# A change to a kernel

A Trainium2 kernel in Tile. Each change is traced through the code before it is run; then its result is given, and at the end why.

## The inputs

From the reference program:

~~~python
D_MODEL = 1024
BATCH = 1
SEQ = 1024
DEPTH = 2
SSD_HEAD_DIM = 64
SSD_WIDTH = D_MODEL
SSD_HEADS = SSD_WIDTH // SSD_HEAD_DIM
SSD_GROUPS = 4
SSD_STATE = 128
SSD_CONV = 4
SSD_CHUNK = 128
SSD_CONV_CH = SSD_WIDTH + 2 * SSD_GROUPS * SSD_STATE
DA_QK_DIM = 64
DA_V_DIM = 128
DA_HEADS = D_MODEL // DA_V_DIM
DA_QK_WIDTH = DA_HEADS * 2 * DA_QK_DIM
DA_WIDTH = DA_HEADS * DA_V_DIM
Q_BLOCK = 128
REL_BUCKETS = 32
REL_MAX_DIST = 128
EVEN_SPLITS = (SSD_WIDTH, SSD_CONV_CH, SSD_HEADS, DA_QK_WIDTH, DA_QK_WIDTH, DA_WIDTH, DA_WIDTH)
EVEN_IN = sum(EVEN_SPLITS)
EVEN_MIX = SSD_WIDTH + DA_WIDTH
HG_HEAD_DIM = 128
HG_WIDTH = 2 * D_MODEL
HG_HEADS = HG_WIDTH // HG_HEAD_DIM
HG_CHUNK = 16
ODD_IN = 4 * HG_WIDTH
N_EVEN = (DEPTH + 1) // 2
N_ODD = DEPTH // 2
EPS = 1e-6
kernel_name = "ssd_diffattn_hgrn2_hybrid"
_first_inputs = setup_inputs
_narrow_inputs = setup_inputs
~~~

The reference program's inputs, by name, type and shape:

~~~text
x: float32 [1, 1024, 1024]
norm_w: float32 [2, 1024]
final_norm_w: float32 [1024]
rel_bias: float32 [32, 8]
even_w_in: float32 [1, 1024, 7184]
even_w_out: float32 [1, 2048, 1024]
conv_w: float32 [1, 4, 2048]
conv_b: float32 [1, 2048]
dt_bias: float32 [1, 16]
A_log: float32 [1, 16]
D_skip: float32 [1, 16]
ssd_norm_w: float32 [1, 1024]
lambda_q1: float32 [1, 64]
lambda_k1: float32 [1, 64]
lambda_q2: float32 [1, 64]
lambda_k2: float32 [1, 64]
subln_w: float32 [1, 128]
odd_w_in: float32 [1, 1024, 8192]
odd_w_out: float32 [1, 2048, 1024]
hgrn_lower_bounds: float32 [2, 2048]
hgrn_norm_w: float32 [1, 128]
~~~

## The kernel

This version passes the check below.

~~~python
import math
from contextlib import ExitStack
import numpy as np
import concourse.bass as bass
import concourse.tile as tile
from concourse import mybir
from concourse._compat import with_exitstack
F32 = mybir.dt.float32
F32R = mybir.dt.float32r
U8 = mybir.dt.uint8
AF = mybir.ActivationFunctionType
ALU = mybir.AluOpType
PSUM = bass.MemoryType.PSUM
DRAM = bass.MemoryType.DRAM
P = 128
L = 1024
D = 1024
NT = L // P
KT = D // P
EPS = 1e-6
NEG = -1.0e30
WB = 256
Z0, X0, B0, C0, DT0 = 0, 1024, 2048, 2560, 3072
AQ0, AK0, AV0, AG0 = 3088, 4112, 5136, 6160
HQ0, HF0, HI0, HG0 = 0, 2048, 4096, 6144
LAM_INIT = 0.8 - 0.6 * math.exp(-0.3 * 0)
def host_consts():
    c = {}
    c["ident"] = np.eye(P, dtype=np.float32)
    c["triu"] = np.triu(np.ones((P, P), np.float32))
    m = np.arange(384)
    rel = 255 - m
    n = np.maximum(rel, 0)
    large = 16 + (np.log(np.maximum(n, 1).astype(np.float32) / np.float32(16))
                  / np.float32(math.log(8.0)) * np.float32(16)).astype(np.int32)
    bucket = np.where(n < 16, n, np.minimum(large, 31))
    oh = np.zeros((33, 384), np.float32)
    oh[bucket, m] = (rel >= 0).astype(np.float32)
    oh[32] = np.where(rel < 0, NEG, 0.0)
    c["onehot"] = oh
    s = (np.arange(P) % 32)[:, None]
    reg = []
    for h, lo, hi in ((1, 0, 1), (2, 0, 2), (4, 2, 4), (4, 0, 2), (8, 0, 8), (16, 8, 16), (16, 0, 8)):
        seg, j = np.meshgrid(np.arange(16 // h), np.arange(h), indexing="ij")
        t = (seg * 2 * h + h + j).reshape(1, -1)
        o = s % (2 * h)
        reg.append(np.tile((s // (2 * h) == t // (2 * h)) & (o >= lo) & (o < hi), (1, NT)))
    c["lvmask"] = np.concatenate(reg, axis=1).astype(np.float32)
    c["dgmask"] = np.tile(s == np.arange(32)[None, :], (1, NT)).astype(np.float32)
    return c
SLOTS = {
    "u": (4096, 16), "w_hi": (8192, 2), "w_lo": (8192, 2), "w_raw": (4096, 2),
    "A": (4096, 11), "V": (4096, 4), "G": (4096, 2), "p0": (4096, 2), "p1": (4096, 1),
    "wT": (4096, 1), "bt": (4096, 1), "o": (2048, 2), "ey": (2048, 1), "th": (2048, 1),
    "cm": (1024, 1), "junk": (512, 1), "ph": (1024, 2),
}
BANKS = {"pj": (1, 2), "s1": (1, 2), "big": (2, 2)}
def bc(ap, shape):
    return ap.broadcast_to(shape)
class Net:
    def __init__(self, ctx, tc, a):
        self.tc, self.nc, self.a = tc, tc.nc, a
        nc = self.nc
        self.const = ctx.enter_context(tc.tile_pool(name="const", bufs=1))
        self.dram = ctx.enter_context(tc.tile_pool(name="dram", bufs=1, space=DRAM))
        self.sb = ctx.enter_context(tc.tile_pool(name="sb", bufs=1))
        self.sm = ctx.enter_context(tc.tile_pool(name="sm", bufs=4))
        self.pp = ctx.enter_context(tc.tile_pool(name="pp", bufs=1, space=PSUM))
        self.wspecs, self.wtiles, self.wpos = [], {}, 0
        self.mhalf = self.const.tile([P, 16], F32, name="mhalf")
        nc.gpsimd.memset(self.mhalf, -0.5)
        self.ident = self.const.tile([P, P], F32, name="ident")
        nc.sync.dma_start(self.ident, a["ident"])
    def t(self, tag, shape, dt=F32):
        assert int(np.prod(shape[1:])) * (1 if dt == U8 else 4) <= SLOTS[tag][0], (tag, shape)
        return self.sb.tile(list(shape), dt, name=tag, tag=tag, bufs=SLOTS[tag][1])
    def ps(self, tag, shape=None):
        n, b = BANKS[tag]
        return self.pp.tile(shape or [P, n * 512], F32, name=tag, tag=tag, bufs=b)
    def _wprep(self, i):
        if i >= len(self.wspecs) or i in self.wtiles:
            return
        nc = self.nc
        src, row0, cols = self.wspecs[i]
        hi = self.t("w_hi", [P, KT, WB], F32R)
        lo = self.t("w_lo", [P, KT, WB], F32R)
        for q in range(2):
            raw = self.t("w_raw", [P, KT // 2, WB])
            k0 = q * (KT // 2)
            o = 0
            for c0, n in cols:
                nc.sync.dma_start(
                    raw[:, :, o:o + n],
                    src[row0 + k0 * P:row0 + (k0 + KT // 2) * P, c0:c0 + n].rearrange(
                        "(k p) n -> p k n", p=P))
                o += n
            hq, lq = hi[:, k0:k0 + KT // 2, :], lo[:, k0:k0 + KT // 2, :]
            if True:
                nc.scalar.copy(hq, raw)
                nc.vector.tensor_tensor(lq, raw, hq.bitcast(F32), op=ALU.subtract)
        self.wtiles[i] = (hi, lo)
    def wnext(self):
        i = self.wpos
        self.wpos += 1
        self._wprep(i)
        self._wprep(i + 1)
        return self.wtiles[i]
    def rstd(self, dst, ss, scale, eps):
        nc = self.nc
        n = ss.shape[-1]
        t = self.sm.tile([P, 16], F32, name="rs_t", bufs=2)
        nc.vector.tensor_scalar(t[:, :n], ss, scale, eps, op0=ALU.mult, op1=ALU.add)
        nc.gpsimd.tensor_tensor(dst, t[:, :n], self.mhalf[:, :n], op=ALU.pow)
    def alloc_u(self):
        return ([self.t("u", [P, L], F32R) for _ in range(KT)],
                [self.t("u", [P, L], F32R) for _ in range(KT)])
    def u_block(self, u, k, hf, blocks, wcol):
        nc = self.nc
        pt = self.ps("s1")
        for j in range(4):
            nc.tensor.transpose(out=pt[:, j * P:(j + 1) * P], in_=blocks[j], identity=self.ident)
        sl = slice(hf * 512, hf * 512 + 512)
        nc.scalar.activation(u[0][k][:, sl], pt, AF.Identity, scale=wcol)
        nc.vector.scalar_tensor_tensor(u[1][k][:, sl], pt, wcol, u[0][k][:, sl].bitcast(F32),
                                       op0=ALU.mult, op1=ALU.subtract)
    def mm_cm(self, out, w, mt, u, hf):
        nc = self.nc
        (wh, wl), (uh, ul) = w, u
        sl = slice(hf * 512, hf * 512 + 512)
        ms = slice(mt * P, mt * P + P)
        n = 0
        for k in range(KT):
            for ww, uu in ((wh, uh), (wh, ul), (wl, uh)):
                nc.tensor.matmul(out, lhsT=ww[:, k, ms], rhs=uu[k][:, sl],
                                 start=(n == 0), stop=(n == 3 * KT - 1))
                n += 1
    def mm_tm(self, out, w, uh, ul):
        nc = self.nc
        wh, wl = w
        n = 0
        for k in range(KT):
            for uu, ww in ((uh, wh), (uh, wl), (ul, wh)):
                nc.tensor.matmul(out, lhsT=uu[k], rhs=ww[:, k, :],
                                 start=(n == 0), stop=(n == 3 * KT - 1))
                n += 1
    def proj_v(self, u):
        nc = self.nc
        w = self.wnext()
        vs = []
        for q in range(2):
            v = self.t("V", [P, 4, WB])
            for j2 in range(2):
                pj = self.ps("pj")
                for j in range(2):
                    sl = slice((q * 4 + j2 * 2 + j) * P, (q * 4 + j2 * 2 + j + 1) * P)
                    self.mm_tm(pj[:, j * WB:j * WB + WB], w, [x[:, sl] for x in u[0]], [x[:, sl] for x in u[1]])
                with self.tc.high_priority(200):
                    nc.scalar.copy(v[:, 2 * j2:2 * j2 + 2, :], pj.rearrange("p (t n) -> p t n", n=WB))
            vs.append(v)
        return lambda c, hh: vs[c // 4][:, c % 4, hh * P:hh * P + P]
    def proj_gate(self, u, tags):
        nc = self.nc
        w = self.wnext()
        gs = []
        for mt in range(2):
            g = self.t(tags[mt], [P, L])
            for hf in range(2):
                sl = slice(hf * 512, hf * 512 + 512)
                pj = self.ps("pj")
                self.mm_cm(pj, w, mt, u, hf)
                self.silu2(g[:, sl], pj)
            gs.append(g)
        return gs
    def silu2(self, out, pj, view=lambda z: z):
        nc = self.nc
        th = self.t("th", [P, 512])
        with self.tc.high_priority(200):
            nc.scalar.activation(th, pj, AF.Tanh, scale=0.5)
            nc.vector.scalar_tensor_tensor(out, view(th), 1.0, view(pj), op0=ALU.add, op1=ALU.mult)
def setup_rows(S):
    nc, a, const = S.nc, S.a, S.const
    S.triu = const.tile([P, P], F32, name="triu")
    nc.sync.dma_start(S.triu, a["triu"])
    S.ones = const.tile([P, P], F32, name="ones")
    nc.gpsimd.memset(S.ones, 1.0)
    plan = [("norm_w", a["norm_w"].rearrange("l (k p) -> (l k) p", p=P), 16),
            ("ssd_norm_w", a["ssd_norm_w"].rearrange("o (k p) -> (o k) p", p=P), 8),
            ("conv_b", a["conv_b"].rearrange("o (k p) -> (o k) p", p=P), 16),
            ("subln_w", a["subln_w"], 1),
            ("hgrn_norm_w", a["hgrn_norm_w"], 1),
            ("lb", a["hgrn_lower_bounds"].rearrange("l (k p) -> (l k) p", p=P), 32)]
    n = sum(x[2] for x in plan)
    rows = S.t("wT", [P, 2, P])
    o, at = 0, {}
    for name, ap, k in plan:
        nc.sync.dma_start(rows[o:o + k, 0, :], ap)
        at[name] = slice(o, o + k)
        o += k
    nc.sync.dma_start(rows[0:64, 1, :], a["conv_w"].rearrange("o w (k p) -> (o w k) p", p=P))
    pt = S.ps("s1")
    nc.tensor.transpose(out=pt[:, :n], in_=rows[:n, 0, :], identity=S.ident[:n, :n])
    nc.tensor.transpose(out=pt[:, P:P + 64], in_=rows[0:64, 1, :], identity=S.ident[:64, :64])
    cols = const.tile([P, n], F32, name="cols")
    nc.vector.tensor_copy(cols, pt[:, :n])
    S.norm_c = cols[:, at["norm_w"]]
    S.ssdw = cols[:, at["ssd_norm_w"]]
    S.cols, S.at = cols, at
    S.convw = const.tile([P, 4, 16], F32, name="convw")
    nc.vector.tensor_scalar(S.convw.rearrange("p w k -> p (w k)"), pt[:, P:P + 64], 0.5, None,
                            op0=ALU.mult)
    S.convb = const.tile([P, 16], F32, name="convb")
    nc.vector.tensor_scalar(S.convb, cols[:, at["conv_b"]], 0.5, None, op0=ALU.mult)
def setup_rest(S):
    nc, a, const = S.nc, S.a, S.const
    cols, at = S.cols, S.at
    S.dcol = const.tile([P, 8], F32, name="dcol")
    for hh in range(2):
        nc.gpsimd.dma_start(S.dcol[64 * hh:64 * hh + 64], bc(a["D_skip"][:, hh::2], [64, 8]))
    S.subw = const.tile([P, 1], F32, name="subw")
    nc.vector.tensor_scalar(S.subw, cols[:, at["subln_w"]], 0.5 * (1.0 - LAM_INIT), None, op0=ALU.mult)
    S.hgw = const.tile([P, 1], F32, name="hgw")
    nc.vector.tensor_scalar(S.hgw, cols[:, at["hgrn_norm_w"]], 0.25, None, op0=ALU.mult)
    lb = cols[:, at["lb"]]
    b0, b1 = lb[:, 0:16], lb[:, 16:32]
    pk = S.t("bt", [P, 1024])
    t = pk[:, 0:128].rearrange("p (a b) -> p a b", b=16)
    nc.vector.tensor_tensor(t[:, 0], b0, b1, op=ALU.max)
    nc.vector.tensor_tensor(t[:, 1], b0, t[:, 0], op=ALU.subtract)
    nc.vector.tensor_tensor(t[:, 2], b1, t[:, 0], op=ALU.subtract)
    nc.scalar.activation(t[:, 1:3], t[:, 1:3], AF.Exp)
    nc.vector.tensor_tensor(t[:, 3], t[:, 1], t[:, 2], op=ALU.add)
    nc.vector.reciprocal(t[:, 4], t[:, 3])
    nc.vector.tensor_tensor(t[:, 1], t[:, 1], t[:, 4], op=ALU.mult)
    nc.vector.tensor_tensor(t[:, 2], t[:, 2], t[:, 4], op=ALU.mult)
    nc.vector.tensor_tensor(t[:, 5], t[:, 1], t[:, 2], op=ALU.add)
    nc.vector.tensor_tensor(t[:, 5], t[:, 5], t[:, 1], op=ALU.subtract)
    S.fB = const.tile([P, 16], F32, name="fB")
    S.fA = const.tile([P, 16], F32, name="fA")
    S.fN = const.tile([P, 16], F32, name="fN")
    nc.vector.tensor_scalar(S.fB, t[:, 5], -0.5, 0.5, op0=ALU.mult, op1=ALU.add)
    nc.vector.tensor_scalar(S.fA, t[:, 5], 0.5, 0.5, op0=ALU.mult, op1=ALU.add)
    nc.vector.tensor_scalar(S.fN, t[:, 5], 0.5, -0.5, op0=ALU.mult, op1=ALU.add)
    lq = pk[:, 128:384].rearrange("p (a b) -> p a b", b=64)
    for i, nm in enumerate(("lambda_q1", "lambda_k1", "lambda_q2", "lambda_k2")):
        nc.gpsimd.dma_start(lq[:, i, :], bc(a[nm], [P, 64]))
    ls = pk[:, 512:514]
    for i in range(2):
        pr = pk[:, 384 + 64 * i:448 + 64 * i]
        nc.vector.tensor_tensor(pr, lq[:, 2 * i], lq[:, 2 * i + 1], op=ALU.mult)
        nc.vector.tensor_reduce(ls[:, i:i + 1], pr, axis=mybir.AxisListType.X, op=ALU.add)
    nc.scalar.activation(ls, ls, AF.Exp)
    S.nlam = const.tile([P, 1], F32, name="nlam")
    nc.vector.tensor_tensor(S.nlam, ls[:, 1:2], ls[:, 0:1], op=ALU.subtract)
    nc.vector.tensor_scalar(S.nlam, S.nlam, -LAM_INIT, None, op0=ALU.add)
    S.far = const.tile([P, 8], F32, name="far")
    nc.gpsimd.dma_start(S.far, bc(a["rel_bias"][31:32, :], [P, 8]))
    S.tz_d = S.dram.tile([8, P * 384], F32, name="tz_d")
    relb = S.t("G", [33, 8])
    nc.gpsimd.memset(relb[32:33], 1.0)
    nc.gpsimd.dma_start(relb[0:32], a["rel_bias"])
    oh = S.t("G", [33, 384])
    nc.gpsimd.dma_start(oh, a["onehot"])
    pe = S.ps("s1")
    nc.tensor.matmul(pe[:8, :384], lhsT=relb, rhs=oh, start=True, stop=True)
    es = S.t("o", [8, 384])
    nc.scalar.copy(es, pe[:8, :384])
    nc.gpsimd.dma_start(S.tz_d.rearrange("h (p w) -> h p w", w=384), bc(es.unsqueeze(1), [8, P, 384]))
def softplus(S, out, x, ax, e, s, s2):
    nc = S.nc
    nc.vector.tensor_scalar(ax, x, -1.0, None, op0=ALU.mult)
    nc.vector.tensor_tensor(ax, ax, x, op=ALU.min)
    nc.scalar.activation(e, ax, AF.Exp)
    nc.vector.tensor_scalar(s2, e, 2.0, None, op0=ALU.add)
    nc.vector.reciprocal(s, s2)
    nc.vector.tensor_tensor(s, s, e, op=ALU.mult)
    nc.vector.tensor_tensor(s2, s, s, op=ALU.mult)
    K = 9
    nc.vector.tensor_scalar(e, s2, 2.0 / (2 * K + 1), None, op0=ALU.mult)
    for k in range(K - 1, 0, -1):
        nc.vector.scalar_tensor_tensor(e, e, 2.0 / (2 * k + 1), s2, op0=ALU.add, op1=ALU.mult)
    nc.vector.scalar_tensor_tensor(e, e, 2.0, s, op0=ALU.add, op1=ALU.mult)
    nc.vector.scalar_tensor_tensor(out, x, 0.0, e, op0=ALU.max, op1=ALU.add)
def dt_stage(S, u):
    nc, a, const = S.nc, S.a, S.const
    raw = S.t("junk", [P, KT, 16])
    nc.sync.dma_start(raw, a["even_w_in"][0, :, DT0:DT0 + 16].rearrange("(k p) n -> p k n", p=P))
    w2 = S.t("cm", [P, KT, 32], F32R)
    nc.scalar.copy(w2[:, :, 0:16], raw)
    nc.vector.tensor_tensor(w2[:, :, 16:32], raw, w2[:, :, 0:16].bitcast(F32), op=ALU.subtract)
    uh, ul = u
    dsb = S.t("wT", [32, L])
    for hf in range(2):
        pd = S.ps("s1")
        n = 0
        for k in range(KT):
            for uu in (uh, ul):
                nc.tensor.matmul(pd[:32], lhsT=w2[:, k, :], rhs=uu[k][:, hf * 512:hf * 512 + 512],
                                 start=(n == 0), stop=(n == 2 * KT - 1))
                n += 1
        nc.scalar.copy(dsb[:, hf * 512:hf * 512 + 512], pd[:32])
    pt = S.ps("s1")
    for c in range(NT):
        nc.tensor.transpose(out=pt[:, c * 32:c * 32 + 32], in_=dsb[:, c * P:c * P + P],
                            identity=S.ident[:32, :32])
    ptv = pt[:, :256].rearrange("p (c n) -> p c n", n=32)
    pk = S.t("bt", [P, 8, P])
    dtb, Ab = pk[:, 6, 0:16], pk[:, 6, 16:32]
    nc.sync.dma_start(dtb, bc(a["dt_bias"], [P, 16]))
    nc.sync.dma_start(Ab, bc(a["A_log"], [P, 16]))
    nc.scalar.activation(Ab, Ab, AF.Exp)
    nc.vector.tensor_scalar(Ab, Ab, -1.0, None, op0=ALU.mult)
    xf, avf = pk[:, 0], pk[:, 5]
    v3 = lambda z: z.rearrange("p (c h) -> p c h", h=16)
    x, av = v3(xf), v3(avf)
    nc.vector.tensor_copy(x, ptv[:, :, 0:16])
    nc.vector.tensor_tensor(x, x, ptv[:, :, 16:32], op=ALU.add)
    nc.vector.tensor_tensor(x, x, bc(dtb.unsqueeze(1), [P, NT, 16]), op=ALU.add)
    S.dt, S.acs, S.tot, S.dec = (z[:, i] for z in [S.t("ph", [P, 2, NT, 16]) for _ in range(2)] for i in range(2))
    softplus(S, S.dt.rearrange("p c h -> p (c h)"), xf, pk[:, 1], pk[:, 2], pk[:, 3], pk[:, 4])
    nc.vector.tensor_tensor(av, S.dt, bc(Ab.unsqueeze(1), [P, NT, 16]), op=ALU.mult)
    pa = S.ps("s1")
    nc.tensor.matmul(pa[:, 0:128], lhsT=S.triu, rhs=avf, start=True, stop=True)
    nc.tensor.matmul(pa[:, 128:256], lhsT=S.ones, rhs=avf, start=True, stop=True)
    nc.vector.tensor_copy(S.acs.rearrange("p c h -> p (c h)"), pa[:, 0:128])
    nc.vector.tensor_copy(S.tot.rearrange("p c h -> p (c h)"), pa[:, 128:256])
    nc.vector.tensor_tensor(S.dec, S.tot, S.acs, op=ALU.subtract)
    nc.scalar.activation(S.dec, S.dec, AF.Exp)
    nc.scalar.activation(S.tot, S.tot, AF.Exp)
    ar = S.t("p1", [16, L])
    for hf in range(2):
        pr = S.ps("s1")
        for j in range(4):
            nc.tensor.matmul(pr[:16, j * P:j * P + P], lhsT=av[:, hf * 4 + j, :], rhs=S.triu,
                             start=True, stop=True)
        nc.vector.tensor_copy(ar[:, hf * 512:hf * 512 + 512], pr[:16])
    S.acs_d = S.dram.tile([16, L], F32, name="acs_d")
    nc.sync.dma_start(S.acs_d, ar)
def ssd_proj(S, u, g):
    nc = S.nc
    def conv(w, cis):
        outs = [S.t("A", [P, L]) for _ in range(2)]
        rps = [S.t("V", [P, L]) for _ in range(2)]
        for hf in range(2):
            for mt in range(2):
                ci = cis[mt]
                pj = S.ps("pj")
                S.mm_cm(pj, w, mt, u, hf)
                sl = slice(hf * 512, hf * 512 + 512)
                with S.tc.high_priority(200):
                    nc.scalar.copy(rps[mt][:, sl], pj)
                    nc.scalar.activation(outs[mt][:, sl], pj, AF.Identity, bias=S.convb[:, ci:ci + 1],
                                         scale=S.convw[:, 3, ci:ci + 1])
        for mt in range(2):
            cv, rp, ci = outs[mt], rps[mt], cis[mt]
            for k in range(2, -1, -1):
                d = 3 - k
                nc.vector.scalar_tensor_tensor(cv[:, d:], rp[:, :L - d], S.convw[:, k, ci:ci + 1], cv[:, d:],
                                               op0=ALU.mult, op1=ALU.add)
            th = S.t("p1", [P, L])
            nc.scalar.activation(th, cv, AF.Tanh)
            nc.vector.scalar_tensor_tensor(cv, th, 1.0, cv, op0=ALU.add, op1=ALU.mult)
        return outs
    xs = conv(S.wnext(), (2 * g, 2 * g + 1))
    if g == 0:
        dt_stage(S, u)
    Bt, Ct = conv(S.wnext(), (8 + g, 12 + g))
    zg = S.proj_gate(u, "AA")
    return xs, Bt, Ct, zg
def ssd_core(S, g, xs, Bt, Ct, zg, ya):
    nc = S.nc
    hs = slice(4 * g, 4 * g + 4)
    st = None
    pod = None
    for c in range(NT):
        cs = slice(c * P, c * P + P)
        R = S.t("G", [P, 4, P])
        nc.sync.dma_start(R, bc(S.acs_d[hs, cs].unsqueeze(0), [P, 4, P]))
        pt = S.ps("s1")
        nc.tensor.matmul(pt[:, 384:512], lhsT=Bt[:, cs], rhs=Ct[:, cs], start=True, stop=True)
        for b in range(2):
            nc.tensor.transpose(out=pt[:, b * P:b * P + P], in_=xs[b][:, cs], identity=S.ident)
        if c < NT - 1:
            nc.tensor.transpose(out=pt[:, 256:384], in_=Bt[:, cs], identity=S.ident)
        pk = S.t("bt" if c % 3 == 2 else "p0", [P, 1024])
        X = pk[:, 0:256].rearrange("p (h d) -> p h d", d=64)
        Xd = pk[:, 256:512].rearrange("p (h d) -> p h d", d=64)
        sn = pk[:, 512:768].rearrange("p (h d) -> p h d", d=64)
        cb, Bk = pk[:, 768:896], pk[:, 896:1024]
        nc.vector.tensor_tensor(X, pt[:, 0:256].rearrange("p (h d) -> p h d", d=64),
                                bc(S.dt[:, c, hs].unsqueeze(2), [P, 4, 64]), op=ALU.mult)
        nc.vector.tensor_tensor(cb, pt[:, 384:512], S.triu, op=ALU.mult)
        for h in range(4):
            nc.vector.tensor_scalar(R[:, h], R[:, h], S.acs[:, c, 4 * g + h:4 * g + h + 1], 0.0,
                                    op0=ALU.subtract, op1=ALU.min)
        nc.scalar.activation(R, R, AF.Exp)
        sc = S.t("wT", [P, 4, P])
        nc.vector.tensor_tensor(sc, R, bc(cb.unsqueeze(1), [P, 4, P]), op=ALU.mult)
        if c % 2 == 0:
            pod = S.ps("big", [P, 2, 2, 256])
        j = (c % 2) * P
        for b in range(2):
            if c > 0:
                nc.tensor.matmul(pod[:, 0, b, j:j + P], lhsT=st[:, 2 * b:2 * b + 2, :], rhs=Ct[:, cs],
                                 start=True, stop=True)
            for hh in range(2):
                nc.tensor.matmul(pod[64 * hh:64 * hh + 64, 1, b, j:j + P], lhsT=X[:, 2 * b + hh],
                                 rhs=sc[:, 2 * b + hh], start=True, stop=True)
        if c < NT - 1:
            nc.gpsimd.tensor_tensor(Xd, X, bc(S.dec[:, c, hs].unsqueeze(2), [P, 4, 64]), op=ALU.mult)
            nc.scalar.copy(Bk, pt[:, 256:384])
            pu = pt[:, 0:256].rearrange("p (h d) -> p h d", d=64)
            nc.tensor.matmul(pu, lhsT=Bk, rhs=Xd, start=True, stop=True)
            if c == 0:
                nc.scalar.copy(sn, pu)
            else:
                nc.vector.tensor_tensor(sn, st, bc(S.tot[:, c, hs].unsqueeze(2), [P, 4, 64]), op=ALU.mult)
                nc.vector.tensor_tensor(sn, sn, pu, op=ALU.add)
            st = sn
        if c % 2 == 1:
            c2 = slice((c - 1) * P, (c + 1) * P)
            ea = S.t("ey", [P, 2, 256])
            for hh in range(2):
                nc.sync.dma_start(ea[64 * hh:64 * hh + 64],
                                  bc(S.acs_d[4 * g + hh:4 * g + 4:2, c2].unsqueeze(0), [64, 2, 256]))
            nc.scalar.activation(ea, ea, AF.Exp)
            t = S.t("o", [P, 2, 256])
            f = P if c == 1 else 0
            nc.vector.tensor_tensor(t[:, :, f:], pod[:, 0, :, f:], ea[:, :, f:], op=ALU.mult)
            nc.vector.tensor_tensor(t[:, :, f:], t[:, :, f:], pod[:, 1, :, f:], op=ALU.add)
            if f:
                nc.vector.tensor_copy(t[:, :, :f], pod[:, 1, :, :f])
            for b in range(2):
                nc.vector.scalar_tensor_tensor(t[:, b], xs[b][:, c2], S.dcol[:, 2 * g + b:2 * g + b + 1],
                                               t[:, b], op0=ALU.mult, op1=ALU.add)
            for b in range(2):
                nc.vector.tensor_tensor(t[:, b], t[:, b], zg[b][:, c2], op=ALU.mult)
            sq = S.t("th", [P, 2, 256])
            nc.scalar.activation(sq, t, AF.Square)
            if g == 0:
                nc.gpsimd.tensor_tensor(S.ysq[:, c2], sq[:, 0], sq[:, 1], op=ALU.add)
            else:
                for b in range(2):
                    nc.gpsimd.tensor_tensor(S.ysq[:, c2], S.ysq[:, c2], sq[:, b], op=ALU.add)
            nc.sync.dma_start(ya[2 * g:2 * g + 2, :, c2].rearrange("b p t -> p b t"), t)
def att_qk(S, u):
    nc = S.nc
    w = S.wnext()
    rows = slice(0, 64), slice(64, 128)
    qs = [S.t("A", [P, L], F32R) for _ in range(2)]
    for hf in range(2):
        sl = slice(hf * 512, hf * 512 + 512)
        pj = S.ps("pj")
        S.mm_cm(pj, w, 0, u, hf)
        for m in range(2):
            q, src = qs[m], pj[rows[m]]
            with S.tc.high_priority(200):
                nc.scalar.activation(q[rows[m], sl], src, AF.Copy, scale=0.125)
                nc.vector.scalar_tensor_tensor(q[rows[1 - m], sl], src, 0.125, q[rows[m], sl].bitcast(F32),
                                               op0=ALU.mult, op1=ALU.subtract)
    kh = S.t("A", [P, L], F32R)
    kbs = [S.t("A", [P, L], F32R) for _ in range(2)]
    for hf in range(2):
        sl = slice(hf * 512, hf * 512 + 512)
        pj = S.ps("pj")
        S.mm_cm(pj, w, 1, u, hf)
        with S.tc.high_priority(200):
            nc.scalar.copy(kh[:, sl], pj)
            for m in range(2):
                nc.vector.tensor_tensor(kbs[m][rows[m], sl], pj[rows[m]], kh[rows[m], sl].bitcast(F32),
                                        op=ALU.subtract)
    for m in range(2):
        nc.gpsimd.dma_start(kbs[m][rows[1 - m]], kh[rows[m]])
    return [(qs[m], kbs[m], qs[m][rows[m]], kh[rows[m]]) for m in range(2)]
def att_core(S, h, qk, V, sg, yb, tail):
    nc = S.nc
    hh = h % 2
    near = S.t("ph" if h % 2 else "cm", [P, 256])
    nc.sync.dma_start(near, S.tz_d[h, 127:127 + P * 383].rearrange("(p w) -> p w", w=383)[:, 0:256])
    def soft(i):
        n = (i + 1) * P
        isl = slice(i * P, i * P + P)
        pp, zz = [], []
        for m in range(2):
            s = S.ps("big")
            for k0 in range(0, n, 512):
                kn = min(512, n - k0)
                for j in range(2):
                    q, k = qk[m][2 * j:2 * j + 2]
                    nc.tensor.matmul(s[:, k0:k0 + kn], lhsT=q[:, isl], rhs=k[:, k0:k0 + kn],
                                     start=(j == 0), stop=(j == 1))
            mx = S.sm.tile([P, 1], F32, name="mx")
            p = S.t(f"p{m}", [P, L])
            f = max(n - 256, 0)
            nc.vector.tensor_tensor_reduce(p[:, f:n], s[:, f:n], near[:, 256 - (n - f):], 1.0, -3.0e38,
                                           op0=ALU.add, op1=ALU.max, accum_out=mx)
            if f:
                mf = S.sm.tile([P, 1], F32, name="mf")
                nc.vector.tensor_tensor_reduce(p[:, :f], s[:, :f], bc(S.far[:, h:h + 1], [P, f]), 1.0, -3.0e38,
                                               op0=ALU.add, op1=ALU.max, accum_out=mf)
                nc.vector.tensor_scalar(mx, mx, mf, -1.0, op0=ALU.max, op1=ALU.mult)
            else:
                nc.vector.tensor_scalar(mx, mx, -1.0, None, op0=ALU.mult)
            z = S.sm.tile([P, 1], F32, name=f"z{m}")
            nc.scalar.activation(p[:, :n], p[:, :n], AF.Exp, bias=mx, accum_out=z)
            pp.append(p)
            zz.append(z)
        r = S.sm.tile([P, 2], F32, name="rr", bufs=8)
        nc.vector.reciprocal(r[:, 0:1], zz[1])
        nc.vector.scalar_tensor_tensor(r[:, 0:1], r[:, 0:1], zz[0], S.nlam, op0=ALU.mult, op1=ALU.mult)
        nc.vector.reciprocal(r[:, 1:2], zz[0])
        nc.vector.scalar_tensor_tensor(pp[0][:, :n], pp[1][:, :n], r[:, 0:1], pp[0][:, :n],
                                       op0=ALU.mult, op1=ALU.add)
        return pp[0], r[:, 1:2]
    def values(i, w, iz, po):
        n = (i + 1) * P
        wT = S.t("wT", [P, L])
        for k0 in range(0, n, 512):
            kn = min(512, n - k0)
            pt = S.ps("s1")
            for j in range(kn // P):
                nc.tensor.transpose(out=pt[:, j * P:j * P + P],
                                    in_=w[:, k0 + j * P:k0 + j * P + P], identity=S.ident)
            nc.scalar.copy(wT[:, k0:k0 + kn], pt[:, :kn])
        for j in range(i + 1):
            nc.tensor.matmul(po[:, i % 4, :], lhsT=wT[:, j * P:j * P + P], rhs=V(j, hh),
                             start=(j == 0), stop=(j == i))
        zis.append(iz)
    def norm(q, po):
        o = S.t("o", [P, 4, P])
        so = S.sm.tile([P, 4], F32, name="so")
        for iq in range(4):
            nc.scalar.activation(o[:, iq], po[:, iq], AF.Copy, scale=zis[iq])
        for iq in range(4):
            jk = S.t("junk", [P, P])
            nc.scalar.activation(jk, o[:, iq], AF.Square, accum_out=so[:, iq:iq + 1])
        ro = S.sm.tile([P, 4], F32, name="ro")
        S.rstd(ro, so, 1.0 / P, EPS)
        nc.vector.tensor_tensor(o, o, bc(ro.unsqueeze(2), [P, 4, P]), op=ALU.mult)
        def tail():
            pt = S.ps("s1")
            for iq in range(4):
                nc.tensor.transpose(out=pt[:, iq * P:iq * P + P], in_=o[:, iq], identity=S.ident)
            sl = slice(q * 512, q * 512 + 512)
            emit_y(S, pt, S.subw, sg[:, sl], yb[:, sl])
        return tail
    zis = []
    po = None
    w = soft(0)
    for i in range(8):
        nxt = soft(i + 1) if i < 7 else None
        if i % 4 == 0:
            po = S.ps("s1", [P, 4, P])
        values(i, *w, po)
        w = nxt
        if i % 4 == 1 and tail is not None:
            tail()
        if i % 4 == 3:
            tail = norm(i // 4, po)
            zis = []
    return tail
def emit_y(S, pt, wcol, gate, dst):
    nc = S.nc
    y = S.t("ey", [P, 512])
    nc.vector.scalar_tensor_tensor(y, pt, wcol, gate, op0=ALU.mult, op1=ALU.mult)
    nc.sync.dma_start(dst, y)
def load_y(S, y_d, hf, wcols, tiles):
    nc = S.nc
    sl = slice(hf * 512, hf * 512 + 512)
    for k in range(0, 16, 2):
        raw = S.t("w_raw", [P, 2, 512])
        nc.sync.dma_start(raw, y_d(k)[:, :, sl].rearrange("b p t -> p b t"))
        for j in range(2):
            tag = "u" if hf == 0 else (["A"] * 9 + ["bt" if wcols is None else "A", "V", "V", "G", "G", "p0", "p0"])[k + j]
            y = S.t(tag, [P, 2, 512], F32R)
            if wcols is not None and k < 8:
                w = wcols[:, k + j:k + j + 1]
                nc.scalar.activation(y[:, 0], raw[:, j], AF.Identity, scale=w)
                nc.vector.scalar_tensor_tensor(y[:, 1], raw[:, j], w, y[:, 0].bitcast(F32),
                                               op0=ALU.mult, op1=ALU.subtract)
            else:
                nc.scalar.copy(y[:, 0], raw[:, j])
                nc.vector.tensor_tensor(y[:, 1], raw[:, j], y[:, 0].bitcast(F32), op=ALU.subtract)
            tiles.append(y)
        yield
def out_half(S, hf, y, x_d, rs_a, finish, own, ahead):
    nc = S.nc
    part = lambda k0, i, t: [z[:, i, t * P:t * P + P] for z in y[k0:k0 + KT]]
    ss = S.sm.tile([P, 4, 4], F32, name="ss4", bufs=2)
    x1s = []
    for cb in range(4):
        x1 = S.t((("V", "V", "A", "A" if rs_a is None else "bt"), ("p1", "wT", "V", "V"))[hf][cb], [P, 4, WB])
        nc.sync.dma_start(x1, x_d[hf * 512:hf * 512 + 512, cb * WB:cb * WB + WB].rearrange(
            "(t p) n -> p t n", p=P))
        x1s.append(x1)
        w = S.wnext()
        for t2 in range(2):
            pa = S.ps("pj", [P, 2, WB])
            ts_ = slice(2 * t2, 2 * t2 + 2)
            for t in range(2):
                S.mm_tm(pa[:, t], w, part(0, 0, 2 * t2 + t), part(0, 1, 2 * t2 + t))
            if rs_a is None:
                nc.vector.tensor_tensor(x1[:, ts_], pa, x1[:, ts_], op=ALU.add)
            else:
                for t in range(2):
                    tok = hf * 4 + 2 * t2 + t
                    nc.vector.scalar_tensor_tensor(x1[:, 2 * t2 + t], pa[:, t], rs_a[:, tok:tok + 1],
                                                   x1[:, 2 * t2 + t], op0=ALU.mult, op1=ALU.add)
    if own is not None:
        next(own)
    for cb in range(4):
        x1 = x1s[cb]
        w = S.wnext()
        pb = S.ps("big", [P, 4, WB])
        for t2 in range(2):
            for t in range(2 * t2, 2 * t2 + 2):
                S.mm_tm(pb[:, t], w, part(KT, 0, t), part(KT, 1, t))
            ts_ = slice(2 * t2, 2 * t2 + 2)
            nc.vector.tensor_tensor(x1[:, ts_], pb[:, ts_], x1[:, ts_], op=ALU.add)
            for t in range(2 * t2, 2 * t2 + 2):
                jk = S.t("cm", [P, WB])
                nc.scalar.activation(jk, x1[:, t], AF.Square, accum_out=ss[:, t, cb:cb + 1])
            if finish.early is not None:
                finish.early(hf, cb, t2, x1[:, ts_])
        if ahead is not None:
            next(ahead)
            next(ahead)
    rss = []
    for t2 in range(2):
        sr = S.sm.tile([P, 2], F32, name="sr2", bufs=4)
        nc.vector.tensor_reduce(sr, ss[:, 2 * t2:2 * t2 + 2], axis=mybir.AxisListType.X, op=ALU.add)
        rs = S.sm.tile([P, 2], F32, name="rs2", bufs=4)
        S.rstd(rs, sr, 1.0 / D, EPS)
        rss += [rs[:, 0:1], rs[:, 1:2]]
    finish(hf, x1s, rss)
def out_both(S, y_d, wcols, x_d, rs_a, finish):
    ys = [], []
    first = load_y(S, y_d, 0, wcols, ys[0])
    for _ in range(7):
        next(first)
    ahead = load_y(S, y_d, 1, wcols, ys[1])
    out_half(S, 0, ys[0], x_d, rs_a, finish, first, ahead)
    out_half(S, 1, ys[1], x_d, rs_a, finish, None, None)
def wspecs(a):
    W, WO = a["even_w_in"][0], a["even_w_out"][0]
    specs = []
    for g in range(4):
        specs += [(W, 0, [(X0 + g * WB, WB)]), (W, 0, [(B0 + g * P, P), (C0 + g * P, P)]),
                  (W, 0, [(Z0 + g * WB, WB)])]
    for h in range(8):
        specs.append((W, 0, [(AQ0 + h * P, P), (AK0 + h * P, P)]))
        if h == 0:
            specs.append((W, 0, [(AV0, WB)]))
        if h % 2 == 0:
            specs.append((W, 0, [(AG0 + h * P, WB)]))
        elif h < 7:
            specs.append((W, 0, [(AV0 + (h + 1) * P, WB)]))
    out = lambda w: [(w, half * D, [(cb * WB, WB)]) for _ in range(2) for half in range(2)
                     for cb in range(4)]
    l0 = specs + out(WO)
    W, WO = a["odd_w_in"][0], a["odd_w_out"][0]
    specs = []
    for h in range(16):
        specs.append((W, 0, [(HQ0 + h * P, P), (HF0 + h * P, P)]))
        if h == 0:
            specs.append((W, 0, [(HI0, WB)]))
        if h % 2 == 0:
            specs.append((W, 0, [(HG0 + h * P, WB)]))
        elif h < 15:
            specs.append((W, 0, [(HI0 + (h + 1) * P, WB)]))
    return l0, specs + out(WO)
def norm_first(S, x, wcol):
    nc = S.nc
    u = S.alloc_u()
    for hf in range(2):
        xs = []
        if hf:
            S._wprep(0)
        for j in range(4):
            t = hf * 4 + j
            xt = S.t("A", [P, D])
            nc.sync.dma_start(xt, x[t * P:t * P + P, :])
            jk = S.t("p0", [P, D])
            ss = S.sm.tile([P, 1], F32, name="ss1")
            if j % 2:
                nc.vector.tensor_tensor_reduce(jk, xt, xt, 1.0, 0.0, op0=ALU.mult, op1=ALU.add, accum_out=ss)
            else:
                nc.scalar.activation(jk, xt, AF.Square, accum_out=ss)
            rs = S.sm.tile([P, 1], F32, name="rs1")
            S.rstd(rs, ss, 1.0 / D, EPS)
            nc.vector.tensor_scalar(xt, xt, rs, None, op0=ALU.mult)
            xs.append(xt)
        if hf == 0:
            setup_rows(S)
            wcol = wcol(S)
        for k in range(KT):
            S.u_block(u, k, hf, [z[:, k * P:k * P + P] for z in xs], wcol[:, k:k + 1])
    return u
def next_norm(S, u, x1_d, wcol):
    nc = S.nc
    def finish(hf, x1s, rs):
        for cb, x1 in enumerate(x1s):
            nc.scalar.dma_start(x1_d[hf * 512:hf * 512 + 512, cb * WB:cb * WB + WB].rearrange(
                "(t p) n -> p t n", p=P), x1)
            if hf == 0:
                xn = [S.t("o", [P, 2, WB]) for _ in range(2)]
            else:
                xn = S.t("G", [P, 4, WB])
                xn = [xn[:, 0:2], xn[:, 2:4]]
            for t in range(4):
                if t % 2:
                    nc.scalar.activation(xn[t // 2][:, t % 2], x1[:, t], AF.Copy, scale=rs[t])
                else:
                    nc.vector.tensor_scalar(xn[t // 2][:, t % 2], x1[:, t], rs[t], None, op0=ALU.mult)
            for j in range(2):
                k = 2 * cb + j
                if u[0] is None:
                    u[0], u[1] = S.alloc_u()
                S.u_block(u, k, hf, [xn[t // 2][:, t % 2, j * P:j * P + P] for t in range(4)], wcol[:, k:k + 1])
    finish.early = None
    return finish
def layer0(S, x, x1_d, u1):
    nc, a = S.nc, S.a
    ya = S.dram.tile([8, P, L], F32, name="ya")
    yb = S.dram.tile([8, P, L], F32, name="yb")
    u = norm_first(S, x, lambda S: S.norm_c[:, 0:8])
    for g in range(4):
        pr = ssd_proj(S, u, g)
        if g == 0:
            setup_rest(S)
            S.ysq = S.t("V", [P, L])
        ssd_core(S, g, *pr, ya)
    pz = S.ps("s1")
    for c in range(NT):
        nc.tensor.matmul(pz[:, c:c + 1], lhsT=S.ysq[:, c * P:c * P + P], rhs=S.ones[:, 0:1],
                         start=True, stop=True)
    rsa = S.const.tile([P, NT], F32, name="rsa")
    S.rstd(rsa, pz[:, 0:NT], 1.0 / D, 4.0 * EPS)
    V = sg = tail = None
    for h in range(8):
        qk = att_qk(S, u)
        if h == 0:
            V = Vn = S.proj_v(u)
        if h % 2 == 0:
            V = Vn
            sg = S.proj_gate(u, (("G", "G"), ("bt", "G"), ("G", "bt"), ("G", "G"))[h // 2])
        elif h < 7:
            Vn = S.proj_v(u)
        tail = att_core(S, h, qk, V, sg[h % 2], yb[h], tail)
    tail()
    out_both(S, lambda k: ya[k:k + 2] if k < 8 else yb[k - 8:k - 6], S.ssdw, x, rsa,
             next_norm(S, u1, x1_d, S.norm_c[:, 8:16]))
def layer1(S, x1_d, u, out):
    nc, a = S.nc, S.a
    yo = S.dram.tile([16, P, L], F32, name="yo")
    dgm = S.t("ph", [P, 256])
    nc.gpsimd.dma_start(dgm, a["dgmask"])
    lvm = S.t("ph", [P, 7 * 32]).bitcast(U8).rearrange("p (l n) -> p l n", l=7)
    for o, n in ((0, 4), (4, 3)):
        lvf = S.t("th", [P, n * P])
        nc.gpsimd.dma_start(lvf, a["lvmask"][:, o * P:(o + n) * P])
        nc.vector.tensor_copy(lvm[:, o:o + n], lvf.rearrange("p (l n) -> p l n", n=P))
    atts = []
    for i in range(2):
        t = S.t("G", [P, NT, P])
        nc.gpsimd.memset(t, 0.0)
        atts.append(t)
    tail = None
    for h in range(16):
        w = S.wnext()
        f, k = (S.t("A", [P, L]) for _ in range(2))
        g1 = []
        for hf in range(2):
            sl = slice(hf * 512, hf * 512 + 512)
            pj = S.ps("pj")
            S.mm_cm(pj, w, 0, u, hf)
            g1.append(S.t("A", [P, 16, 48]))
            S.silu2(g1[hf][:, :, 0:32], pj, lambda z: z.rearrange("p (b t) -> p b t", t=32))
            pj = S.ps("pj")
            S.mm_cm(pj, w, 1, u, hf)
            th = S.t("th", [P, 512])
            with S.tc.high_priority(200):
                nc.scalar.activation(th, pj, AF.Tanh, scale=0.5)
            nc.vector.tensor_scalar(f[:, sl], th, S.fB[:, h:h + 1], S.fA[:, h:h + 1],
                                    op0=ALU.mult, op1=ALU.add)
            nc.gpsimd.tensor_scalar(k[:, sl], th, S.fN[:, h:h + 1], S.fB[:, h:h + 1],
                                    op0=ALU.mult, op1=ALU.add)
        if tail is not None:
            tail()
        if h == 0:
            V = Vn = S.proj_v(u)
        if h % 2 == 0:
            V = Vn
            g2 = S.proj_gate(u, "AA")
        elif h < 15:
            Vn = S.proj_v(u)
        tail = hgrn_core(S, h, g1, f, k, V, g2[h % 2], atts[h % 2], lvm, dgm, yo)
    tail()
    fws = []
    for i in range(2):
        fw = S.t("o", [P, 512])
        nc.gpsimd.dma_start(fw, bc(a["final_norm_w"][i * 512:i * 512 + 512].unsqueeze(0), [P, 512]))
        fws += [fw[:, 0:WB], fw[:, WB:]]
    def early(hf, cb, t2, x1):
        nc.vector.tensor_tensor(x1, x1, bc(fws[cb].unsqueeze(1), [P, 2, WB]), op=ALU.mult)
    def finish(hf, x1s, rs):
        for t in range(4):
            for cb, x1 in enumerate(x1s):
                if cb == 3:
                    nc.scalar.activation(x1[:, t], x1[:, t], AF.Copy, scale=rs[t])
                else:
                    nc.vector.tensor_scalar(x1[:, t], x1[:, t], rs[t], None, op0=ALU.mult)
            for cb, x1 in enumerate(x1s):
                if t % 2:
                    cs = slice(cb * WB, cb * WB + WB)
                    r0 = hf * 512 + (t - 1) * P
                    (nc.sync if cb % 2 else nc.scalar).dma_start(
                        out[r0:r0 + 2 * P, cs].rearrange("(t p) n -> p t n", p=P), x1[:, t - 1:t + 1])
    finish.early = early
    out_both(S, lambda k: yo[k:k + 2], None, x1_d, None, finish)
def hgrn_core(S, hd, g1, f, K, V, g2, att, lvm, dgm, yo):
    nc = S.nc
    hh = hd % 2
    Q = S.t("p0", [P, L])
    T = S.t("p1", [P, L])
    Ts, o2 = {1: f}, 0
    for h in (1, 2, 4, 8, 16, 32, 64):
        Ts[2 * h] = T[:, o2:o2 + L // (2 * h)]
        o2 += L // (2 * h)
    def halves(z, h):
        v = z.rearrange("p (n two h) -> p n two h", two=2, h=h)
        return v[:, :, 0, :], v[:, :, 1, :]
    def up_q(h):
        t0, t1 = halves(Ts[h], 1)
        q = halves(Q, h)[1]
        nc.vector.tensor_tensor(q, q, bc(t0, [P, L // (2 * h), h]), op=ALU.mult)
        nc.vector.tensor_tensor(Ts[2 * h].unsqueeze(2), t0, t1, op=ALU.mult)
    def up_k(h):
        k = halves(K, h)[0]
        nc.vector.tensor_tensor(k, k, bc(halves(Ts[h], 1)[1], [P, L // (2 * h), h]), op=ALU.mult)
    def take(dst, h, hf):
        nc.scalar.copy(dst, halves(Q[:, hf * 512:hf * 512 + 512], h)[1])
    def far(g, h, hf):
        t = Ts[h // 2].rearrange("p (n four) -> p n four", four=4)
        n = 512 // (2 * h)
        nc.vector.tensor_tensor(g[:, 2].rearrange("p (n h) -> p n h", h=h),
                                halves(Q[:, hf * 512:hf * 512 + 512], h)[1],
                                bc(t[:, hf * n:hf * n + n, 1:2], [P, n, h]), op=ALU.mult)
    def weights(dst, rhs):
        for c in range(NT):
            for b in range(4):
                blk = c * 4 + b
                nc.tensor.matmul(dst(slice(32 * b, 32 * b + 32), c), lhsT=K[:, blk * 32:blk * 32 + 32],
                                 rhs=rhs(blk // 16, blk % 16), start=True, stop=True)
    big = S.ps("big")
    l1 = big[:, 0:384].rearrange("p (c t) -> p c t", t=48)
    l2 = big[:, 512:896].rearrange("p (r n) -> p r n", n=P)
    for hf in range(2):
        v = lambda z: z[:, hf * 512:hf * 512 + 512].rearrange("p (b t) -> p b t", t=32)
        nc.vector.tensor_tensor(v(Q), g1[hf][:, :, 0:32], v(f), op=ALU.mult)
        nc.scalar.copy(g1[hf][:, :, 32:48], halves(Q[:, hf * 512:hf * 512 + 512], 1)[1].rearrange(
            "p (b t) one -> p b (t one)", t=16))
    weights(lambda ps, c: l1[ps, c], lambda hf, b: g1[hf][:, b])
    up_q(1)
    up_k(1)
    def pair_of_levels(dst, h):
        gs = [S.t("A", [P, 3, 256]) for _ in range(2)]
        for hf in range(2):
            take(gs[hf][:, 0].rearrange("p (n h) -> p n h", h=h), h, hf)
        up_q(h)
        for hf in range(2):
            take(gs[hf][:, 1].rearrange("p (n h) -> p n h", h=2 * h), 2 * h, hf)
            far(gs[hf], 2 * h, hf)
        weights(lambda ps, c: dst[ps, :, c * 16:c * 16 + 16], lambda hf, b: gs[hf][:, :, b * 16:b * 16 + 16])
        up_q(2 * h)
        up_k(h)
        up_k(2 * h)
    pair_of_levels(l2, 2)
    lv2 = S.ps("big")
    l3 = lv2[:, 512:896].rearrange("p (r n) -> p r n", n=P)
    pair_of_levels(l3, 8)
    for c in range(NT):
        for b in range(2):
            s0 = c * P + 64 * b
            nc.tensor.matmul(lv2[64 + 32 * b:96 + 32 * b, c * 32:c * 32 + 32],
                             lhsT=K[:, s0:s0 + 32], rhs=Q[:, s0 + 32:s0 + 64], start=True, stop=True)
    up_q(32)
    up_k(32)
    for c in range(NT):
        s0 = c * P
        nc.tensor.matmul(lv2[0:64, c * 64:c * 64 + 64],
                         lhsT=K[:, s0:s0 + 64], rhs=Q[:, s0 + 64:s0 + P], start=True, stop=True)
    up_q(64)
    up_k(64)
    tp = Ts[128]
    cm = S.t("cm", [P, NT, 32])
    cmf = cm.rearrange("p c t -> p (c t)")
    nc.vector.tensor_tensor(cm, l1[:, :, 0:32], dgm.rearrange("p (c t) -> p c t", t=32), op=ALU.mult)
    nc.vector.copy_predicated(cm.rearrange("p c (t two) -> p c t two", two=2)[:, :, :, 1],
                              lvm[:, 0].rearrange("p (c t) -> p c t", t=16), l1[:, :, 32:48])
    for i, h, src in ((1, 2, l2[:, 0]), (2, 4, l2[:, 1]), (3, 4, l2[:, 2]),
                      (4, 8, l3[:, 0]), (5, 16, l3[:, 1]), (6, 16, l3[:, 2])):
        v = lambda z: z.rearrange("p (n h) -> p n h", h=h)
        nc.vector.copy_predicated(halves(cmf, h)[1], v(lvm[:, i]), v(src))
    for b in range(4):
        nc.vector.tensor_copy(att[32 * b:32 * b + 32, :, 32 * b:32 * b + 32], cm[32 * b:32 * b + 32])
    for b in range(2):
        nc.scalar.copy(att[64 * b:64 * b + 32, :, 64 * b + 32:64 * b + 64],
                       lv2[64 + 32 * b:96 + 32 * b, 0:256].rearrange("p (c t) -> p c t", t=32))
    nc.scalar.copy(att[0:64, :, 64:128], lv2[0:64, 0:512].rearrange("p (c t) -> p c t", t=64))
    Kt = S.t("wT", [P, NT, P])
    st = S.t("bt", [P, NT, P])
    for q in range(2):
        n = 4 - q
        pk = S.ps("s1", [P, 4, P])
        for j in range(n):
            c = q * 4 + j
            nc.tensor.transpose(out=pk[:, j, :], in_=K[:, c * P:c * P + P], identity=S.ident)
        nc.scalar.copy(Kt[:, q * 4:q * 4 + n], pk[:, :n])
    for q in range(2):
        pu = S.ps("s1", [P, 4, P])
        for j in range(4 - q):
            c = q * 4 + j
            nc.tensor.matmul(pu[:, j, :], lhsT=Kt[:, c, :], rhs=V(c, hh), start=True, stop=True)
        for j in range(4 - q):
            c = q * 4 + j
            if c == 0:
                nc.vector.tensor_copy(st[:, 1], pu[:, 0])
            else:
                nc.vector.scalar_tensor_tensor(st[:, c + 1], st[:, c], tp[:, c:c + 1], pu[:, j],
                                               op0=ALU.mult, op1=ALU.add)
    po = S.ps("big", [P, NT, P])
    for c in range(NT):
        cs = slice(c * P, c * P + P)
        nc.tensor.matmul(po[:, c, :], lhsT=att[:, c, :], rhs=V(c, hh), start=True, stop=(c == 0))
        if c > 0:
            nc.tensor.matmul(po[:, c, :], lhsT=Q[:, cs], rhs=st[:, c], start=False, stop=True)
    def tail():
        for q in range(2):
            qs = slice(q * 4, q * 4 + 4)
            so = S.sm.tile([P, 4], F32, name="so")
            for j in range(4):
                jk = S.t("junk", [P, P])
                nc.scalar.activation(jk, po[:, q * 4 + j], AF.Square, accum_out=so[:, j:j + 1])
            ro = S.sm.tile([P, 4], F32, name="ro")
            S.rstd(ro, so, 0.25 / P, EPS)
            on = S.t("o", [P, 4, P])
            nc.vector.tensor_tensor(on, po[:, qs], bc(ro.unsqueeze(2), [P, 4, P]), op=ALU.mult)
            pt = S.ps("s1")
            for j in range(4):
                nc.tensor.transpose(out=pt[:, j * P:j * P + P], in_=on[:, j], identity=S.ident)
            sl = slice(q * 512, q * 512 + 512)
            emit_y(S, pt, S.hgw, g2[:, sl], yo[hd, :, sl])
    return tail
@with_exitstack
def trunk_kernel(ctx, tc, a, out):
    S = Net(ctx, tc, a)
    w0, w1 = wspecs(a)
    S.wspecs = w0 + w1
    x1_d = S.dram.tile([L, D], F32, name="x1_d")
    u1 = [None, None]
    layer0(S, a["x"][0], x1_d, u1)
    layer1(S, x1_d, u1, out)
_INS = ["x", "norm_w", "final_norm_w", "rel_bias", "even_w_in", "even_w_out", "conv_w", "conv_b", "dt_bias",
        "A_log", "D_skip", "ssd_norm_w", "lambda_q1", "lambda_k1", "lambda_q2", "lambda_k2", "subln_w",
        "odd_w_in", "odd_w_out", "hgrn_lower_bounds", "hgrn_norm_w"]
def kernel(**inputs):
    import concourse.bacc as _bacc
    from concourse.bass_utils import run_bass_kernel_spmd as _run
    nc = _bacc.Bacc("TRN2", target_bir_lowering=False, num_devices=1)
    arrays, args = {}, {}
    full = {n: np.ascontiguousarray(inputs[n]) for n in _INS}
    full.update(host_consts())
    for name, v in full.items():
        arrays[f"in_{name}"] = v
        args[name] = nc.dram_tensor(f"in_{name}", v.shape, mybir.dt.from_np(v.dtype), kind="ExternalInput").ap()
    out = nc.dram_tensor("out_x", (1, L, D), F32, kind="ExternalOutput").ap()
    with tile.TileContext(nc, schedule_with_timeline_sim=True) as tc:
        trunk_kernel(tc, args, out[0])
    r = _run(nc, [arrays], core_ids=[0])
    return r.results[0]["out_x"]
~~~

## The check

Each version is built for the chip and then run in the instruction-level simulator with its race detector on. The run must end, and the outputs must be finite and agree with the reference within bounds. A version can fail by a data race, a semaphore race, a deadlock, NaN or inf, wrong values, a read of memory that it has not written, or a refusal by the build. The simulator fills memory that was never written with NaN and refuses most reads of bytes that still belong to an earlier tile. Tile gives a tile its slot at its first write; tiles of one tag take their slots in the order in which the code first writes them, while other ready work may be reordered; a deadlock over slots is found when the kernel is built.

## Change 1, to the kernel above

~~~diff
--- before.py
+++ after.py
@@ -134,15 +134,13 @@
                 nc.tensor.matmul(out, lhsT=ww[:, k, ms], rhs=uu[k][:, sl],
                                  start=(n == 0), stop=(n == 3 * KT - 1))
                 n += 1
-    def mm_tm(self, out, w, uh, ul):
+    def mm_tm(self, out, w, uh, ul, ks=range(KT)):
         nc = self.nc
         wh, wl = w
-        n = 0
-        for k in range(KT):
-            for uu, ww in ((uh, wh), (uh, wl), (ul, wh)):
+        for k in ks:
+            for j, (uu, ww) in enumerate(((uh, wh), (uh, wl), (ul, wh))):
                 nc.tensor.matmul(out, lhsT=uu[k], rhs=ww[:, k, :],
-                                 start=(n == 0), stop=(n == 3 * KT - 1))
-                n += 1
+                                 start=(k == 0 and j == 0), stop=(k == KT - 1 and j == 2))
     def proj_v(self, u):
         nc = self.nc
         w = self.wnext()
@@ -566,10 +564,10 @@
 def load_y(S, y_d, hf, wcols, tiles):
     nc = S.nc
     sl = slice(hf * 512, hf * 512 + 512)
-    for k in range(0, 16, 2):
-        raw = S.t("w_raw", [P, 2, 512])
-        nc.sync.dma_start(raw, y_d(k)[:, :, sl].rearrange("b p t -> p b t"))
-        for j in range(2):
+    for k, n in [(k, 2) for k in range(0, 14, 2)] + [(14, 1), (15, 1)]:
+        raw = S.t("w_raw" if n == 2 else "th", [P, n, 512])
+        nc.sync.dma_start(raw, y_d(k, n)[:, :, sl].rearrange("b p t -> p b t"))
+        for j in range(n):
             tag = "u" if hf == 0 else (["A"] * 9 + ["bt" if wcols is None else "A", "V", "V", "G", "G", "p0", "p0"])[k + j]
             y = S.t(tag, [P, 2, 512], F32R)
             if wcols is not None and k < 8:
@@ -592,6 +590,8 @@
         nc.sync.dma_start(x1, x_d[hf * 512:hf * 512 + 512, cb * WB:cb * WB + WB].rearrange(
             "(t p) n -> p t n", p=P))
         x1s.append(x1)
+        if cb == 2 and own is not None:
+            next(own)
         w = S.wnext()
         for t2 in range(2):
             pa = S.ps("pj", [P, 2, WB])
@@ -605,25 +605,37 @@
                     tok = hf * 4 + 2 * t2 + t
                     nc.vector.scalar_tensor_tensor(x1[:, 2 * t2 + t], pa[:, t], rs_a[:, tok:tok + 1],
                                                    x1[:, 2 * t2 + t], op0=ALU.mult, op1=ALU.add)
-    if own is not None:
-        next(own)
-    for cb in range(4):
-        x1 = x1s[cb]
-        w = S.wnext()
-        pb = S.ps("big", [P, 4, WB])
-        for t2 in range(2):
-            for t in range(2 * t2, 2 * t2 + 2):
-                S.mm_tm(pb[:, t], w, part(KT, 0, t), part(KT, 1, t))
-            ts_ = slice(2 * t2, 2 * t2 + 2)
-            nc.vector.tensor_tensor(x1[:, ts_], pb[:, ts_], x1[:, ts_], op=ALU.add)
-            for t in range(2 * t2, 2 * t2 + 2):
-                jk = S.t("cm", [P, WB])
-                nc.scalar.activation(jk, x1[:, t], AF.Square, accum_out=ss[:, t, cb:cb + 1])
-            if finish.early is not None:
-                finish.early(hf, cb, t2, x1[:, ts_])
-        if ahead is not None:
-            next(ahead)
-            next(ahead)
+    yb = lambda t: (part(KT, 0, t), part(KT, 1, t))
+    for cbs in ((0, 1), (2, 3)):
+        ws, pbs = {}, {}
+        early = cbs if own is not None and cbs[0] == 0 else ()
+        for cb in early:
+            ws[cb], pbs[cb] = S.wnext(), S.ps("big", [P, 4, WB])
+            for t in (0, 2):
+                S.mm_tm(pbs[cb][:, t], ws[cb], *yb(t), ks=range(KT - 1))
+        if early:
+            next(own)
+        for cb in early:
+            for t in (0, 2):
+                S.mm_tm(pbs[cb][:, t], ws[cb], *yb(t), ks=range(KT - 1, KT))
+        for cb in cbs:
+            if cb not in early:
+                ws[cb], pbs[cb] = S.wnext(), S.ps("big", [P, 4, WB])
+            x1, w, pb = x1s[cb], ws[cb], pbs[cb]
+            for t2 in range(2):
+                for t in range(2 * t2, 2 * t2 + 2):
+                    if t % 2 or cb not in early:
+                        S.mm_tm(pb[:, t], w, *yb(t))
+                ts_ = slice(2 * t2, 2 * t2 + 2)
+                nc.vector.tensor_tensor(x1[:, ts_], pb[:, ts_], x1[:, ts_], op=ALU.add)
+                for t in range(2 * t2, 2 * t2 + 2):
+                    jk = S.t("cm", [P, WB])
+                    nc.scalar.activation(jk, x1[:, t], AF.Square, accum_out=ss[:, t, cb:cb + 1])
+                if finish.early is not None:
+                    finish.early(hf, cb, t2, x1[:, ts_])
+            for _ in range(2 if cb < 3 else 3):
+                if ahead is not None:
+                    next(ahead)
     rss = []
     for t2 in range(2):
         sr = S.sm.tile([P, 2], F32, name="sr2", bufs=4)
@@ -747,7 +759,7 @@
             Vn = S.proj_v(u)
         tail = att_core(S, h, qk, V, sg[h % 2], yb[h], tail)
     tail()
-    out_both(S, lambda k: ya[k:k + 2] if k < 8 else yb[k - 8:k - 6], S.ssdw, x, rsa,
+    out_both(S, lambda k, n: (ya if k < 8 else yb)[k % 8:k % 8 + n], S.ssdw, x, rsa,
              next_norm(S, u1, x1_d, S.norm_c[:, 8:16]))
 def layer1(S, x1_d, u, out):
     nc, a = S.nc, S.a
@@ -816,7 +828,7 @@
                     (nc.sync if cb % 2 else nc.scalar).dma_start(
                         out[r0:r0 + 2 * P, cs].rearrange("(t p) n -> p t n", p=P), x1[:, t - 1:t + 1])
     finish.early = early
-    out_both(S, lambda k: yo[k:k + 2], None, x1_d, None, finish)
+    out_both(S, lambda k, n: yo[k:k + n], None, x1_d, None, finish)
 def hgrn_core(S, hd, g1, f, K, V, g2, att, lvm, dgm, yo):
     nc = S.nc
     hh = hd % 2
~~~

### Trace

1. The diff, hunk by hunk.
   - `mm_tm` gains `ks`. `start` becomes `k == 0 and j == 0`, `stop` becomes `k == KT - 1 and j == 2`.
   - `load_y` now yields nine times: seven pairs (k = 0..12, raw in `w_raw`), then k = 14 and k = 15 singly, raw in `th`.
   - First loop of `out_half`: `next(own)` moves to cb == 2.
   - Second loop: on the first half, cb 0 and 1 open together in both `big` slots. Tokens t = 0 and 2 run k = 0..6, then `next(own)`, then k = 7, then t = 1 and 3.
   - `ahead` advances 2, 2, 2, 3.
   - The two `y_d` lambdas take `n`.

2. `mm_tm`. For the default `ks`, k = 0, j = 0 is the old n = 0, and k = 7, j = 2 is the old n = 23 = 3·8−1. Calls from `proj_v` and the first loop are therefore unchanged. A split call over 0..6 issues the start and no stop; the call over `range(7, 8)` issues no start and the stop at j = 2. Together they form the same 24 matmuls.

3. Generator counts. `out_both` consumes 7 yields of `first` (k = 0,2,..,12, giving 14 tiles). The eighth comes at cb == 2 (tile 14), the ninth in the early branch (tile 15). `ahead` has 2+2+2+3 = 9 calls for 9 yields, so StopIteration does not arise. In half 1 both arguments are None and `early` is `()`.

4. Does the early partial product index a tile not yet in the list? `yb` is a lambda, evaluated at each call. On the first call `y[8:16]` holds tiles 8..14, seven entries, and `range(KT - 1)` reads indices 0..6. After `next(own)` it is evaluated again with eight entries, and index 7 is tile 15. The list is read correctly both times.

5. DRAM views. k = 0: `ya[0:2]`; k = 6: `ya[6:8]`; k = 8: `yb[0:2]`; k = 14: `yb[6:7]`; k = 15: `yb[7:8]`. In layer 1, `yo[14:15]` and `yo[15:16]`. `tail()` is emitted before `out_both` in both layers, so every writer precedes its reader in code, and Tile makes the RAW waits.

6. The new raw tile: [P, 1, 512] fp32 is 2048 bytes, equal to the `th` limit of 2048, so the assertion holds. `raw[:, j]` has only j = 0. The tag index `k + j` is 14 then 15, both `p0` for half 1 and `u` for half 0, as before. The single `th` slot is used in order own 14, own 15, ahead 14, ahead 15, and each is freed by the copy and subtract that follow it. No `th` user is emitted between them. Pool sizes do not grow.

7. PSUM accumulation. `pb` is [P, 4, 256] fp32, 4096 bytes, two banks: t = 0, 1 in the first, t = 2, 3 in the second. The Trainium skill's PSUM page says a start clears the bits of the whole 2 KiB bank, so two open groups in one bank would damage each other. The early groups are t = 0 and t = 2 of each cb, hence four separate banks over two `big` slots. In code order t = 1 starts only after t = 0 received k = 7, and t = 3 after t = 2. Completed t = 0 data survives, since only bits are cleared.

8. Could the scheduler hoist t = 1's start above t = 0's k = 7, which is waiting for tile 15? Its inputs for k = 0..6 are ready, so the temptation exists. They are TensorE writes to the same bank of the same tensor; Tile's bank-level tracking gives two TensorE instructions queue order there, and matmuls complete in program order according to the skill's TensorE page. The edge holds t = 1 behind t = 0. On the chip a swap would give wrong sums silently, so this is the riskiest spot for values.

9. Bank conflicts between engines. The vector add reads `pb[:, ts_]`, exactly 512 columns, one bank; t2 = 0 reads the bank of t = 0, 1 after both finish, while TensorE works in the other. Cross-engine same-bank pairs in one tensor are serialized.

10. Weight slots: `w_hi` and `w_lo` have two each. Let the second loop's cb 0 use index j. Its `wnext` prepares j+1, into the slot of j−1, whose readers are the first loop's cb 3 and need only tiles 0..7. Then `wnext` for cb 1 prepares j+2, which needs the slot of j. The remaining readers of j (k = 7 and t = 1, 3 of cb 0) are emitted later and need tile 15. Is there a cycle?

11. Following it: the copy into `hi` of j+2 waits for the release of j; release waits for the k = 7 matmuls; these wait for tile 15; tile 15 waits for its raw DMA, a ScalarE copy and a VectorE subtract. The raw sits in `th`, not in `w_raw`, where the two stalled raws of j+2 may occupy both slots. The destination is `u`, whose 16 slots were held by projection operands read for the last time before. Neither resource belongs to the chain. The ScalarE copy for tile 15 is written after the stalled `hi` copy in code, but tags differ, and ready work of another tag may go first, so the slotless copy does not block it in the queue. The chain ends without returning to j+2. The early matmuls of cb 1 use j+1, already prepared.

12. Other waits around this point. `ahead` raws in `w_raw` follow those of j+2, and those drain once cb 0 is finished. `big` for cb 0 and 1 needs earlier `big` tiles released; the last reader in layer 1 is the final `tail()`, and in layer 0 `soft(7)`, both emitted earlier. cb 2 takes the slot of cb 0 after its adds. `x1` of half 0 plus the `A` tiles of half 1: 1+10 in layer 0, 2+9 in layer 1, each exactly 11. `alloc_u` in `finish` still follows every reader of `ys[0]`.

13. Operands. Matmul shapes, F32R operands and the F32 DMAs keep their kinds; no new engine touches PSUM. `ss`, `jk` and `finish.early` run in the same order per cb.

14. Weighing: the riskiest new access is the weight allocation ahead of its slot's last readers, closed by `raw = S.t("w_raw" if n == 2 else "th", ...)`, which keeps tile 15 off the blocked tag. Next is the split accumulation, closed by the choice of t = 0 and 2 in different banks. The forecast is a pass, with the residual risk mostly a slot deadlock.

Verdict before the run: it passes the check (chance of passing: 83 in 100).

### Result

The version passed the check.

## Why change 1 passed

A near version deadlocked:

~~~text
DeadlockException: Deadlock detected!
Tile w_raw_9309 (needed by I-9310, InstDMACopy from kernel.py::569) is waiting for a slot of tag 'w_raw' (without tag= or offset=, a tile's tag is its name) of pool 'sb' (bufs=2); all of that tag's slots are held by w_raw_9258, w_raw_9262.
Tile w_hi_9256 (needed by I-9260, InstTensorCopy from kernel.py::99) is waiting for a slot of tag 'w_hi' (without tag= or offset=, a tile's tag is its name) of pool 'sb' (bufs=2); all of that tag's slots are held by w_hi_9091, w_hi_9203.
If the tiles on a line above must be live at the same time, raise bufs= for their tag or give some of them another tag.
[cut]
~~~

From that version to this one:

~~~diff
--- before.py
+++ after.py
@@ -566,5 +566,5 @@
     sl = slice(hf * 512, hf * 512 + 512)
     for k, n in [(k, 2) for k in range(0, 14, 2)] + [(14, 1), (15, 1)]:
-        raw = S.t("w_raw", [P, n, 512])
+        raw = S.t("w_raw" if n == 2 else "th", [P, n, 512])
         nc.sync.dma_start(raw, y_d(k, n)[:, :, sl].rearrange("b p t -> p b t"))
         for j in range(n):
~~~

The fragile place is the first half's second loop, where `ws[cb], pbs[cb] = S.wnext(), S.ps("big", [P, 4, WB])` runs for cb 0 and 1 before `next(own)` loads tile 15. The call for cb 1 also prepares the following weight, whose `w_hi` needs the slot of cb 0's weight. That slot's readers still include the k = 7 matmuls, which need tile 15. Tile 15 must therefore not need anything the stalled preparation holds. `raw = S.t("w_raw" if n == 2 else "th", [P, n, 512])` ensures this: the single loads use `th`, free at that point.

The near version took `w_raw`, and the message shows the ring. `w_raw_9309`, the load in `load_y`, waits for `w_raw_9258` and `w_raw_9262`. The spacing of ids matches two raw halves of one `_wprep` followed by 42 early matmuls of cb 1. `w_hi_9256` waits for `w_hi_9091` and `w_hi_9203`, the weights of cb 0 and cb 1: 9203 lies 53 ids before 9256, which is the ten of one `_wprep`, one `big` tile and 42 early matmuls of cb 0, and 9091 lies 112 before 9203, which is one `_wprep` and the first loop's cb 3 in layer 0. The message does not name the closing edge: cb 0's remaining matmuls wait for tile 15. The code supplies it.

The deciding rule comes from the code and the message: `w_raw` and `w_hi` have two slots each, and a slot is released only after its tile's last reader. The near version gives no program.

The trace in hindsight. The forecast was right, by the real cause. Steps 10 and 11 decided it: the preparation of j+2 waits for the slot of j, its raws may fill both `w_raw` slots, and tile 15's raw sits in `th`, outside the ring. The near version's message confirms those two held raws. The result settles the slot doubt of step 14 and the split sums of steps 7 and 8 for the simulator; no run on a chip is shown. Step 8 rested on Tile's ordering of same-bank matmuls.

To carry over. When a change requests the next weight before the current weight's last readers have their data, follow that late data's staging tile back: its tag must not be one that the stalled weight preparation can fill.
